# A change to a kernel

A Trainium2 kernel in Tile. Each change is traced through the code before it is run; then its result is given, and at the end why.

## The inputs

From the reference program:

~~~python
D_MODEL = 1024
BATCH = 1
SEQ = 128
DEPTH = 2
DEC_BATCH = 1
DEC_SEQ = 256
PAST_LEN = 128
GRID_W = 64
N_DIR = 2
D_MIX = D_MODEL
GROUP_W = D_MIX // 4
HEAD_DIM = 64
N_HEADS_G = GROUP_W // HEAD_DIM
D_FF = 4 * D_MODEL
MOD_CH = 6
NORM_EPS = 1e-6
LB_FLOOR = 1e-30
RW_LORA_W = 16
RW_LORA_A = 16
RW_LORA_G = 32
RW_GN_EPS = 64e-5
RW_COLS = 3 * GROUP_W + N_DIR * RW_LORA_W + N_DIR * RW_LORA_A + RW_LORA_G
RW_SPLITS = [GROUP_W, 2 * GROUP_W, 3 * GROUP_W, 3 * GROUP_W + N_DIR * RW_LORA_W,
             3 * GROUP_W + N_DIR * RW_LORA_W + N_DIR * RW_LORA_A]
HG_CHUNK = 16
HG_COLS = 5 * GROUP_W
SSD_GROUPS = 2
SSD_STATE = 128
SSD_CHUNK = 64
SS_CONV_CH = GROUP_W + 2 * SSD_GROUPS * SSD_STATE
SS_COLS = GROUP_W + SS_CONV_CH + N_DIR * N_HEADS_G
LRU_C = 8.0
LR_COLS = 2 * GROUP_W
CONV_W = 4
CONV_PAD_L = 2
CONV_PAD_R = 1
P_IN = RW_COLS + HG_COLS + SS_COLS + LR_COLS
kernel_name = 'hybrid_bidir_recurrent_diffusion_step'
_first_inputs = setup_inputs
~~~

The reference program's inputs, by name, type and shape:

~~~text
x_prompt: float32 [1, 128, 1024]
x_sample: float32 [1, 256, 1024]
state_rwkv: float32 [1, 2, 2, 4, 64, 64]
state_hgrn: float32 [1, 2, 2, 4, 64, 64]
state_ssd: float32 [1, 2, 2, 4, 64, 128]
state_lru: float32 [1, 2, 2, 256]
c: float32 [1, 1024]
c_ctx: float32 [1024]
mod_w: float32 [2, 1024, 6144]
mod_b: float32 [2, 6144]
norm_g: float32 [2, 4, 1024]
w_in: float32 [2, 1024, 3688]
w_out: float32 [2, 1024, 1024]
rw_mu: float32 [2, 864]
rw_w0: float32 [2, 2, 256]
rw_w2: float32 [2, 2, 16, 256]
rw_a0: float32 [2, 2, 256]
rw_a2: float32 [2, 2, 16, 256]
rw_g2: float32 [2, 32, 256]
rw_kk: float32 [2, 256]
rw_ka: float32 [2, 256]
rw_rk: float32 [2, 4, 64]
rw_ln_w: float32 [2, 256]
rw_ln_b: float32 [2, 256]
hg_lb: float32 [2, 2, 256]
hg_norm: float32 [2, 256]
ss_conv_w: float32 [2, 4, 768]
ss_conv_b: float32 [2, 768]
ss_dt_bias: float32 [2, 2, 4]
ss_A_log: float32 [2, 2, 4]
ss_D: float32 [2, 4]
ss_norm: float32 [2, 256]
lr_conv_w: float32 [2, 4, 256]
lr_conv_b: float32 [2, 256]
lr_wa: float32 [2, 2, 4, 64, 64]
lr_ba: float32 [2, 2, 256]
lr_wx: float32 [2, 2, 4, 64, 64]
lr_bx: float32 [2, 2, 256]
lr_lam: float32 [2, 2, 256]
mlp_w1: float32 [2, 1024, 4096]
mlp_w2: float32 [2, 4096, 1024]
~~~

## The kernel

This version passes the check below. Parts that the changes do not touch are left out, as marked.

~~~python
import math
from contextlib import ExitStack, contextmanager
import numpy as np
import concourse.bass as bass
import concourse.tile as tile
from concourse import mybir
from concourse._compat import with_exitstack
F32 = mybir.dt.float32
F32R = mybir.dt.float32r
I32 = mybir.dt.int32
AF = mybir.ActivationFunctionType
OP = mybir.AluOpType
AX = mybir.AxisListType
PSUM = bass.MemoryType.PSUM
L = 2
D = 1024
NCTX, NLAT, NT = 128, 256, 384
KT = D // 128
NFF = 32
EPS = 1e-6
GN_EPS = 64e-5
DECAY = math.exp(-0.5)
GELU_C = math.sqrt(2.0 / math.pi)
GAP = 386
NSTASH, HELD, MW = 7, 3, 3
RIGHT = ("hgrn", "ssd", "lru")
ROUND, URGENT, MODS, PSTEP, FIRST = 3000, 24, 0.4, 4, 4
ORD = 9
EARLY, BESIDE = (((0, 1), (0, 2), (1, 0)), ()), (((1, 1), (1, 2)), ())
FRESH = 2
CONV = tuple(range(17, 23)) + (25, 26)
TOK = (0, 130, 258)
LEVELS = (1, 2, 4, 8, 16, 32)
RW0, HG0, SS0, LR0 = 0, 864, 2144, 3176
def _tile_columns():
    r = lambda a, n=128: list(range(a, a + n))
    t = [r(RW0 + 768, 96) + r(SS0 + 1024, 8)]
    t += [r(RW0 + 256), r(RW0 + 384), r(RW0), r(RW0 + 128), r(RW0 + 512), r(RW0 + 640)]
    for p in range(2):
        for part in (2, 3, 0, 1, 4):
            t.append(r(HG0 + part * 256 + p * 128))
    t += [r(SS0 + 256 + 128 * i) for i in range(6)] + [r(SS0 + 128 * i) for i in range(2)]
    t += [r(LR0 + 256 + 128 * i) for i in range(2)] + [r(LR0 + 128 * i) for i in range(2)]
    return t
COLS = _tile_columns()
NTILE = len(COLS)
GROUPS = ("rwkv", "hgrn", "ssd", "lru")
T_HG, T_SS, T_LR = 7, 17, 25
_r = sum((list(range(*{"hgrn": (T_HG, T_SS), "ssd": (T_SS, T_LR), "lru": (T_LR, NTILE)}[k])) for k in RIGHT), [])
ORDER = [0, 1, 3, 5] + _r[:ORD] + [2, 4, 6] + _r[ORD:]
# ... lines 51 to 55 left out
    same = hp == hj
# ... lines 57 to 78 left out
CONST = _constants()
COFF = {}
# ... lines 81 to 84 left out
NCONST = _o
POFF = {}
# ... lines 87 to 92 left out
NPAR = _o
def layout(i):
# ... lines 95 to 117 left out
    for g, nm in enumerate(("lr_wa", "lr_wx")):
# ... lines 119 to 123 left out
    par = np.zeros((L, 128, NPAR), np.float32)
    def put(nm, v):
        off, n = POFF[nm]
        par[:, :, off:off + n] = v
# ... lines 128 to 135 left out
    for nm, src in (("w0", "rw_w0"), ("a0", "rw_a0"), ("kk", "rw_kk"), ("ka", "rw_ka"), ("rk", "rw_rk"),
                    ("lnw", "rw_ln_w"), ("lnb", "rw_ln_b"), ("hgn", "hg_norm"), ("ssn", "ss_norm"),
                    ("scb", "ss_conv_b"), ("lcb", "lr_conv_b"), ("ba", "lr_ba"), ("bx", "lr_bx"),
                    ("lam", "lr_lam"), ("lb", "hg_lb")):
# ... lines 140 to 154 left out
OUTS = {"yp": (NCTX, D), "ys": (NLAT, D), "n_rw": (128, L, 2, 2, 64), "n_hg": (128, L, 2, 2, 64),
        "n_ss": (128, L, 2, 256), "n_lr": (128, L, 2, 2)}
def returned(r):
    rw = r["n_rw"].reshape(2, 64, L, 2, 2, 64).transpose(2, 3, 4, 0, 5, 1).reshape(1, L, 2, 4, 64, 64)
    hg = r["n_hg"].reshape(2, 64, L, 2, 2, 64).transpose(2, 3, 4, 0, 1, 5).reshape(1, L, 2, 4, 64, 64)
    ss = r["n_ss"].transpose(1, 2, 3, 0).reshape(1, L, 2, 4, 64, 128)
    lr = r["n_lr"].transpose(1, 2, 3, 0).reshape(1, L, 2, 256)
    return (r["yp"].reshape(1, NCTX, D), r["ys"].reshape(1, NLAT, D),
            *(np.ascontiguousarray(v) for v in (rw, hg, ss, lr)))
def finished(flow):
    try:
        while True:
            next(flow)
    except StopIteration as e:
        return e.value
class Tensor:
    def __init__(self, tc):
        self.tc, self.engine, self.last = tc, tc.nc.tensor, None
        self.ordered, self.ns = False, 0.0
    def put(self, ins, left, right):
        size = lambda v: math.prod(v.shape[1:])
        if left.dtype == F32R:
            self.ns += 13 + size(right) / 2.4
        elif size(left) == 32:
            self.ns += 250
        elif left.shape[0] == 64:
            self.ns += size(right) * 0.92
        else:
            self.ns += max(224, size(right) * 2.2)
        if self.ordered:
            if self.last is not None:
                self.tc.add_manual_dep(ins.ins, self.last.name, mybir.DependencyInfo(
                    mybir.DependencyClass.NoSync, mybir.DependencyReason.DATA), reason="order of the trace")
            self.last = ins.ins
        return ins
    def matmul(self, out, left, right, **k):
        return self.put(self.engine.matmul(out, left, right, **k), left, right)
    def transpose(self, out, left, right):
        return self.put(self.engine.transpose(out, left, right), left, right)
class Trunk:
    def __init__(self, ctx, tc, a, o):
        self.ctx, self.tc, self.nc, self.a, self.o = ctx, tc, tc.nc, a, o
        nc = tc.nc
        self.T, self.V, self.S, self.G = Tensor(tc), nc.vector, nc.scalar, nc.gpsimd
        pool = lambda name, **k: ctx.enter_context(tc.tile_pool(name=name, **k))
        self.keep = pool("keep", bufs=1)
        self.lay = pool("lay", bufs=1)
        self.wts = pool("wts", bufs=2)
# ... lines 203 to 205 left out
        self.ps = pool("ps", bufs=2, space=PSUM)
        self.n = 0
    def name(self, s):
        self.n += 1
        return f"{s}_{self.n}"
    BANKS = {"pj": 2, "md": 1, "r0": 1, "r1": 1, "r2": 1, "h": 2}
    def bank(self, tag=None):
        if tag is None:
            tag = self.ring[0]
            self.ring.append(self.ring.pop(0))
        return self.ps.tile([128, 512], F32, tag=tag, bufs=self.BANKS[tag], name=self.name(tag))
    def small(self, n, tag, dt=F32, bufs=None):
        k = {} if bufs is None else {"bufs": bufs}
        return self.tiny.tile([128, n], dt, tag=tag, name=self.name(tag), **k)
    def c(self, nm):
        o, n = COFF[nm]
        return self.cst[:, o:o + n]
    def p(self, nm, i=None, n=1):
        o, w = POFF[nm]
        if i is None:
            return self.par[self.l][:, o:o + w]
        return self.par[self.l][:, o + i:o + i + n]
    def rsqrt(self, m, n, tag):
        V = self.V
# ... lines 230 to 233 left out
        V.tensor_scalar(b, m.bitcast(I32), 1, None, op0=OP.logical_shift_right)
        V.tensor_scalar(y.bitcast(I32), b, -1.0, float(0x5F3759DF), op0=OP.mult, op1=OP.add)
        V.tensor_scalar(mh, m, -0.5, None, op0=OP.mult)
        for _ in range(3):
# ... lines 238 to 244 left out
    def start(self):
        nc, a = self.nc, self.a
        self.cst = self.keep.tile([128, NCONST], F32, name="cst")
        nc.sync.dma_start(self.c("ident"), a["cst"][:, 0:128])
        self.par = [self.keep.tile([128, NPAR], F32, name=f"par{l}") for l in range(L)]
        self.csil = self.keep.tile([128, KT, 32], F32, name="csil")
        cond = self.lay.tile([128, KT, 32], F32, tag="row", name="cond")
        nc.sync.dma_start(cond, a["cond"])
        self.home = [a["xp"], a["xs"][0:128], a["xs"][128:256]]
        sg = self.lay.tile([128, KT, 32], F32, tag="mb", name="condsg")
        self.S.activation(sg, cond, AF.Sigmoid)
        self.V.tensor_mul(self.csil, cond, sg)
        self.onec = self.c("ones")[:, 0:1]
        self.pick = self.keep.tile([128, 16], F32R, name="pick")
        h = self.begin()
        self.reset = self.keep.tile([128, NT], F32, name="reset")
        self.G.memset(self.reset, 1.0)
        self.G.memset(self.reset.rearrange("p (c t) -> p c t", t=64)[:, :, 0], 0.0)
        return h
    def begin(self):
        nc, a, V, T = self.nc, self.a, self.V, self.T
        h = self.split_buffers()
        scale, sh = (self.lay.tile([128, KT, 2], F32, tag=t, name=self.name(t)) for t in ("scale", "sh"))
        W, nk = D // 2, KT // 2
        with self.tc.tile_pool(name="first", bufs=1) as pool, self.tc.tile_pool(name=self.name("np"), bufs=2) as self.np:
            ws, mbs, xs = [], [], []
            for f in range(2):
                for k in range(KT):
                    w = pool.tile([128, 2, W], F32, tag=f"w{f}_{k}", name=self.name("w"))
                    src = a["mod_w"][0, k * 128:k * 128 + 128, W * f:]
                    nc.sync.dma_start(w, bass.AP(tensor=src.tensor, offset=src.offset, ap=[[6 * D, 128], [D, 2], [1, W]]))
                    ws.append(w)
                    if f == 0 and k == 0:
                        for l in range(L):
                            nc.sync.dma_start(self.par[l], a["par"][l])
                    if f == 0 and k % 2 and k < 7:
                        t = k // 2
                        x = pool.tile([128, D], F32, tag=f"x{t}", name=self.name("x"))
                        nc.sync.dma_start(x, self.home[t])
                        xs.append(x)
                    if k == 5:
                        mb = self.np.tile([64, W], F32, tag="mb", name=self.name("mb"))
                        src = a["mod_b"][0]
                        nc.sync.dma_start(mb, bass.AP(tensor=src.tensor, offset=src.offset + W * f,
                                                      ap=[[D, 2], [0, 32], [1, W]]))
                        mbs.append(mb)
            banks = {t: [self.bank(b) for b in bs] for t, bs in enumerate((("r0", "r1"), ("r2", "h"), ("h", "md")))}
            self.parameters()
            for t in range(3):
                self.turn_over(xs[t], banks[t])
            for f in range(2):
                ps = self.bank("pj")
                for k in range(KT):
                    for i in range(2):
                        T.matmul(ps[32 * i:32 * i + 32, :W], self.csil[:, k, :], ws[f * KT + k][:, i, :],
                                 start=k == 0, stop=k == KT - 1)
                row = self.np.tile([64, W], F32, tag="row", name=self.name("row"))
                V.tensor_add(row, ps[0:64, :W], mbs[f])
                pt = self.bank("pj")
                for q in range(nk):
                    T.transpose(pt[:, q * 64:q * 64 + 64], row[:, q * 128:q * 128 + 128], self.c("ident")[0:64, 0:64])
                v = pt[:, 0:64 * nk].rearrange("p (q i r) -> p q i r", q=nk, i=2)
                ks = slice(nk * f, nk * f + nk)
                self.S.activation(sh[:, ks, :], v[:, :, 0, 0:2], AF.Copy)
                off = POFF["g1"][0] + nk * f
                V.scalar_tensor_tensor(scale[:, ks, :], v[:, :, 1, 0:2], 1.0,
                                       self.par[0][:, off:off + nk, None].to_broadcast([128, nk, 2]), op0=OP.add, op1=OP.mult)
                for t in range(3):
                    self.modulate(t, ks, banks[t], *h, scale, sh)
        return h
    def state(self, nm, sh):
        t = self.mp.tile([128] + sh, F32, tag=nm, name=self.name(nm))
        self.nc.sync.dma_start(t, self.a[nm][:, self.l])
        return t
    def unit(self, src, pool=None, bufs=2):
        raw = self.wts.tile([128, 1024], F32, tag="raw", name=self.name("raw"), bufs=2)
        self.nc.sync.dma_start(raw, src)
        return self.split_tile(pool or self.wts, "w", raw, 1024, bufs)
    def prepare(self, srcs):
        self.fresh = [self.unit(src, self.ahead, FRESH) for src in srcs]
    def rows_steps(self, w, h, last=None):
        ps = self.bank("pj")
        (whi, wlo), (hhi, hlo) = w, h
        steps = [(w, x, k) for k in range(KT) for w, x in ((whi, hhi), (whi, hlo), (wlo, hhi))]
        cuts = [lambda v: v]
        if last is not None:
            others = slice(0, 3, 2) if last == 1 else slice(0, 2)
            cuts = [lambda v, s=s: v.rearrange("p (t c) -> p t c", t=3)[:, s, :] for s in (others, slice(last, last + 1))]
        for cut in cuts:
            out = cut(ps[:, :NT])
            for i, (w, x, k) in enumerate(steps):
                self.T.matmul(out, w[:, k * 128:k * 128 + 128], cut(x[:, k, :]), start=i == 0, stop=i == 3 * KT - 1)
                if cut is cuts[-1] and i % PSTEP == PSTEP - 1 and i < 3 * KT - 1:
                    yield
        return ps
    def rows_by_tokens(self, w, h, last):
        return finished(self.rows_steps(w, h, last))
    def projection(self, l, n, h):
        early = l and n in ORDER[:FRESH]
        w = self.fresh.pop(0) if early else self.unit(self.a["win"][l, n])
        ps = yield from self.rows_steps(w, h, 2 if early else None)
        t = self.stash.tile([128, GAP + 3], F32, tag="st", name=self.name("st"), bufs=NSTASH)
        if n in CONV:
            for c0, c1 in ((0, 2), (130, 132), (388, 389)):
                self.G.memset(t[:, c0:c1], 0.0)
            self.S.activation(t[:, 2:130], ps[:, :128], AF.Copy)
            self.S.activation(t[:, 132:388], ps[:, 128:NT], AF.Copy)
        else:
            self.S.activation(t[:, :NT], ps[:, :NT], AF.Copy)
        self.made[n] = t
        self.turns.append(n)
        yield
    def tokens_by_cols(self, acc, w, x, t, first, last):
        (whi, wlo), (xh, xl) = w, x
        s = slice(t * 128, t * 128 + 128)
        for a, ww, st, sp in ((xh, whi, first, False), (xh, wlo, False, False), (xl, whi, False, last)):
            for n in range(2):
                self.T.matmul(acc[n], a[:, s], ww[:, n * 512:n * 512 + 512], start=st, stop=sp)
    def accumulate(self, acc, parts, first, held=0, pool=None):
        n = len(parts) - held
        for i, (src, x) in enumerate(parts[:n]):
            w = self.unit(src)
            for t in range(3):
                self.tokens_by_cols(acc[t], w, x, t, first and i == 0, False)
        kept = [(self.unit(src, *((pool, held - 2) if i < held - 2 else ())), x) for i, (src, x) in enumerate(parts[n:])]
        def finish(t):
            for i, (w, x) in enumerate(kept):
                self.tokens_by_cols(acc[t], w, x, t, first and i + n == 0, i == held - 1)
            return acc[t]
        return finish
    def modulation(self, l, g, hold, pool, bank="md", bufs=MW):
        nc, a = self.nc, self.a
        ps = self.bank(bank)
        mb = self.lay.tile([128, 512], F32, tag="mb", name=self.name("mb"))
        src = a["mod_b"][l]
        nc.sync.dma_start(mb, bass.AP(tensor=src.tensor, offset=src.offset + 2048 * g,
                                      ap=[[512, 4], [0, 32], [1, 512]]))
        for k in range(KT):
            w = []
            for q in range(2):
                w.append(pool.tile([128, 2, 512], F32, tag="mw", name=self.name("mw"), bufs=bufs))
                c = 2048 * g + 1024 * q
                nc.sync.dma_start(w[q].rearrange("p j c -> p (j c)"), a["mod_w"][l, k * 128:k * 128 + 128, c:c + 1024])
            for j in range(4):
                self.T.matmul(ps[32 * j:32 * j + 32, :], self.csil[:, k, :], w[j // 2][:, j % 2, :], start=k == 0, stop=k == KT - 1)
            if k < KT - 1:
                yield
        row = self.lay.tile([128, 512], F32, tag="row", name=self.name("row"))
        self.V.tensor_add(row, ps, mb)
        def put(nm, t, j):
            hold[nm] = self.tc.dram_tile([2, D], F32, name=self.name(nm))
            for jj in range(2):
                nc.sync.dma_start(hold[nm][:, 512 * jj:512 * jj + 512], t[32 * (j + jj):32 * (j + jj) + 2, :])
        def scaled(nm, j, gi, plus):
            gp = self.lay.tile([128, 512], F32, tag="mb", name=self.name("gp"))
            src = a["norm_g"][l, gi]
            r = slice(32 * j, 32 * j + 64)
            nc.sync.dma_start(gp[r, :], bass.AP(tensor=src.tensor, offset=src.offset, ap=[[512, 2], [0, 32], [1, 512]]))
            self.V.scalar_tensor_tensor(gp[r, :], row[r, :], plus, gp[r, :], op0=OP.add, op1=OP.mult)
            put(nm, gp, j)
        if g == 0:
            put("sh1", row, 0)
            scaled("sc1", 2, 0, 1.0)
        elif g == 1:
            scaled("g1", 0, 1, 0.0)
            put("sh2", row, 2)
        else:
            scaled("sc2", 0, 2, 1.0)
            scaled("g2", 2, 3, 0.0)
        yield
    def inverse_rms(self, halves):
        acc = self.small(2, "nacc", bufs=6)
        for i, v in enumerate(halves):
            junk = self.np.tile([128, 512], F32, tag="junk", name=self.name("junk"), bufs=1)
            self.S.activation(junk, v, AF.Square, scale=1.0 / 32, accum_out=acc[:, i:i + 1])
        V = self.V
        m, mh, y, t = (self.small(1, n, bufs=6) for n in ("nm", "nh", "ny", "nt"))
        V.tensor_scalar(m, acc[:, 0:1], EPS, None, op0=OP.add)
        self.S.activation(y, acc[:, 1:2], AF.Sqrt, bias=m)
        V.tensor_scalar(mh, acc[:, 1:2], m, -0.5, op0=OP.add, op1=OP.mult)
        V.reciprocal(y, y)
        V.scalar_tensor_tensor(t, y, mh, y, op0=OP.mult, op1=OP.mult)
        V.scalar_tensor_tensor(y, t, 1.5, y, op0=OP.add, op1=OP.mult)
        return y
    def split_buffers(self):
        return tuple(self.hp.tile([128, KT, NT], F32R, tag=t, name=self.name(t)) for t in ("hhi", "hlo"))
    def turn_over(self, x, banks):
        r = self.inverse_rms([x[:, 512 * n:512 * n + 512] for n in range(2)])
        diag = self.np.tile([128, 128], F32, tag="diag", name=self.name("diag"))
        self.V.tensor_scalar(diag, self.c("ident"), r, None, op0=OP.mult)
        for k in range(KT):
            c = slice(k % 4 * 128, k % 4 * 128 + 128)
            self.T.matmul(banks[k // 4][:, c], x[:, k * 128:k * 128 + 128], diag, start=True, stop=True)
    def modulate(self, t, ks, banks, hhi, hlo, scale, sh):
        j = 0 if t == 0 else 1
        s = slice(t * 128, t * 128 + 128)
        h = self.np.tile([128, ks.stop - ks.start, 128], F32, tag="h", name=self.name("h"), bufs=3)
        for k in range(ks.start, ks.stop):
            pt = banks[k // 4][:, k % 4 * 128:k % 4 * 128 + 128]
            self.S.activation(hhi[:, k, s], pt, AF.Identity, bias=sh[:, k, j:j + 1], scale=scale[:, k, j:j + 1])
            self.V.tensor_scalar(h[:, k - ks.start, :], pt, scale[:, k, j:j + 1], sh[:, k, j:j + 1], op0=OP.mult, op1=OP.add)
        self.V.tensor_sub(hlo[:, ks, s], h, hhi[:, ks, s].bitcast(F32))
    def prenorm(self, x, t, pt, hhi, hlo, scale, sh):
        j = 0 if t == 0 else 1
        halves = [x[:, 512 * q:512 * q + 512] for q in range(2)]
        for q in range(2):
            pick = self.pick[:, 8 * j + 4 * q:8 * j + 4 * q + 4, None].to_broadcast([128, 4, 128])
            self.T.matmul(pt[q], sh, pick, start=True, stop=False)
        xs = []
        for q in range(2):
            xs.append(self.np.tile([128, 512], F32, tag=f"xs{q}", name=self.name("xs"), bufs=1))
            (self.G if q else self.V).tensor_mul(xs[q], halves[q], scale[:, j, 512 * q:512 * q + 512])
        r = self.inverse_rms(halves)
        diag = self.np.tile([128, 128], F32, tag="diag", name=self.name("diag"))
        self.V.tensor_scalar(diag, self.c("ident"), r, None, op0=OP.mult)
        s = slice(t * 128, t * 128 + 128)
        for q in range(2):
            for i in range(4):
                c = slice(i * 128, i * 128 + 128)
                self.T.matmul(pt[q][:, c], xs[q][:, c], diag, start=False, stop=i == 3)
            k = slice(4 * q, 4 * q + 4)
            v = pt[q].rearrange("p (k t) -> p k t", k=4)
            self.S.activation(hhi[:, k, s], v, AF.Copy)
            self.V.tensor_sub(hlo[:, k, s], v, hhi[:, k, s].bitcast(F32))
    def postnorm(self, x, acc, gate, t):
        j = 0 if t == 0 else 1
        ys = []
        for n in range(2):
            y = self.np.tile([128, 512], F32, tag="pn", name=self.name("pn"), bufs=3)
            self.V.tensor_mul(y, acc[n], gate[:, j, 512 * n:512 * n + 512])
            ys.append(y)
        r = self.inverse_rms(acc)
        for n in range(2):
            v = x[:, 512 * n:512 * n + 512]
            self.V.scalar_tensor_tensor(v, ys[n], r, v, op0=OP.mult, op1=OP.add)
    def acc_banks(self, tags):
        return [[self.bank(b) for b in bs] for bs in tags]
    def split_tile(self, pool, tag, v, n, bufs=1):
        hi = pool.tile([128, n], F32R, tag=tag + "h", name=self.name(tag + "h"), bufs=bufs)
        lo = pool.tile([128, n], F32R, tag=tag + "l", name=self.name(tag + "l"), bufs=bufs)
        self.S.activation(hi, v, AF.Copy)
        self.V.tensor_sub(lo, v, hi.bitcast(F32))
        return hi, lo
    def mlp(self, l, h, fp, held, pool, tags, beside):
        a, acc = self.a, None
        for half in range(2):
            parts = []
            for f in range(NFF // 2):
                n = half * 16 + f
                w = self.fresh.pop(0) if n < FRESH else self.unit(a["w1"][l, n])
                ps = self.rows_by_tokens(w, h, 1 if n < FRESH else None)
                r = fp.tile([128, NT], F32, tag="relu", name=self.name("relu"), bufs=2)
                self.S.activation(r, ps[:, :NT], AF.Relu)
                self.V.tensor_mul(r, r, r)
                parts.append((a["w2"][l, n], self.split_tile(fp, f"f{f}", r, NT)))
                next(beside, None)
            for _ in beside:
                pass
            acc = acc or self.acc_banks(tags)
            finish = self.accumulate(acc, parts, half == 0, half * held, pool)
        return finish
    @contextmanager
    def residual(self, gate, then, order, side="left", bufs=3):
        nc = self.nc
        rows = lambda v: bass.AP(tensor=v.tensor, offset=v.offset, ap=[[0, 128], [D, 2], [1, D]])
        with self.tc.tile_pool(name=self.name("np"), bufs=2, side=side, reuse_waits="tile") as self.np:
            home, queue, x = self.home, list(order), {}
            def load():
                t = queue.pop(0)
                x[t] = self.np.tile([128, D], F32, tag="x", name=self.name("x"), bufs=bufs)
                nc.sync.dma_start(x[t], home[t])
            for _ in range(bufs):
                load()
            g = self.np.tile([128, 2, D], F32, tag="gate", name=self.name("gate"), bufs=1)
            nc.sync.dma_start(g, rows(gate))
            if then:
                self.home = [self.tc.dram_tile([128, D], F32, name=self.name("xd")) for t in range(3)]
                h = self.split_buffers()
                scale = self.np.tile([128, 2, D], F32, tag="scale", name=self.name("scale"), bufs=1)
                nc.sync.dma_start(scale, rows(then[1]))
                raw, sh = (self.np.tile([128, 128], dt, tag=t, name=self.name(t), bufs=1) for t, dt in (("shr", F32), ("sh", F32R)))
                self.G.memset(raw, 0.0)
                for r in (0, 32):
                    nc.sync.dma_start(raw[r:r + 2 * KT], then[0].rearrange("j (k c) -> (j k) c", c=128))
                self.S.activation(sh, raw, AF.Copy)
                self.V.tensor_sub(sh[32:64], raw[32:64], sh[32:64].bitcast(F32))
            else:
                self.home, h = [self.o["yp"], self.o["ys"][0:128], self.o["ys"][128:256]], None
            def step(t, acc, tags):
                self.postnorm(x[t], acc, g, t)
                for c in [slice(0, D)] if then else [slice(0, 512), slice(512, D)]:
                    nc.sync.dma_start(self.home[t][:, c], x[t][:, c])
                if then:
                    self.prenorm(x[t], t, [self.bank(b) for b in tags], *h, scale, sh)
                if queue:
                    load()
            yield step, h
    def layer(self, l, h):
        a = self.a
        self.l = l
        self.lora = None
        pool = lambda nm, side="left": self.tc.tile_pool(name=f"{nm}{l}", bufs=1, side=side, reuse_waits="tile")
        with pool("mo") as self.mo:
            h = self.mixers(l, h)
        with pool("ff") as fp, pool("kf", "right") as kf, ExitStack() as more:
            beside = iter(())
            if BESIDE[l]:
                beside = self.modulations(BESIDE[l], more.enter_context(pool("mf", "right")), 8)
            tags = ("r0", "r1"), ("r2", "h"), ("h", "md")
            finish = self.mlp(l, h, fp, HELD, kf, tags, beside)
            then = None
            if l + 1 < L:
                self.prepare(a["win"][l + 1, n] for n in ORDER[:FRESH])
                self.l, n = l + 1, self.mods[l + 1]
                then = n["sh1"], n["sc1"]
            with self.residual(self.mods[l]["g2"], then, range(3), bufs=2) as (step, h):
                for t in range(3):
                    step(t, finish(t), tags[t])
        return h
    def run(self):
        self.mods = [{} for _ in range(L)]
        h = self.start()
        for l in range(L):
            h = self.layer(l, h)
    def softplus(self, x, n, tag):
        V = self.V
        y, t, q = (self.small(n, tag + k) for k in ("y", "t", "q"))
        V.tensor_scalar(t, x, -1.0, None, op0=OP.mult)
        V.tensor_tensor(t, t, x, op=OP.max)
        self.S.activation(y, t, AF.Exp, scale=-1.0)
        V.tensor_scalar(t, y, 2.0, None, op0=OP.add)
# ... lines 576 to 581 left out
        V.scalar_tensor_tensor(q, q, 1.0, y, op0=OP.add, op1=OP.mult)
        V.tensor_scalar(t, x, 0.0, None, op0=OP.max)
        V.scalar_tensor_tensor(q, q, 2.0, t, op0=OP.mult, op1=OP.add)
        return q
    def parameters(self):
        V, S = self.V, self.S
        keep = lambda n, nm: self.keep.tile([128, n], F32, name=nm)
        par = lambda l, nm: self.par[l][:, POFF[nm][0]:POFF[nm][0] + POFF[nm][1]]
        self.spn, self.aneg, self.kab = [], [], []
        for l in range(L):
            x = self.small(4, "px")
            V.tensor_scalar(x, par(l, "lam"), -1.0, None, op0=OP.mult)
            t = keep(4, f"spn{l}")
            V.tensor_scalar(t, self.softplus(x, 4, "sp"), -8.0, None, op0=OP.mult)
            self.spn.append(t)
# ... lines 597 to 626 left out
    def mt(self, shape, tag, bufs=1, dt=F32):
        return self.mp.tile(shape, dt, tag=tag, name=self.name(tag), bufs=bufs)
    def conv(self, x, w, b, out):
        self.S.activation(out, x[:, 0:GAP], AF.Identity, bias=b, scale=w[0])
        for j in range(1, 4):
            self.V.scalar_tensor_tensor(out, x[:, j:j + GAP], w[j], out, op0=OP.mult, op1=OP.add)
    def lru(self, l):
        V, S, T = self.V, self.S, self.T
# ... lines 635 to 641 left out
        yb = out = self.mo.tile([128, 2, NT], F32, tag="o_lr", name=self.name("o_lr"))
# ... lines 643 to 661 left out
        V.scalar_tensor_tensor(t, r, 1.0, t, op0=OP.add, op1=OP.mult)
# ... lines 663 to 682 left out
        V.tensor_scalar(y2, y2, 0.044715, 1.0, op0=OP.mult, op1=OP.add)
        V.tensor_mul(y2, y2, yb)
        S.activation(y2, y2, AF.Tanh, scale=GELU_C)
        V.scalar_tensor_tensor(yb, y2, 1.0, yb, op0=OP.add, op1=OP.mult)
# ... lines 687 to 693 left out
    def heads(self, out, lhsT, rhs, start=True, stop=True):
        for r in (slice(0, 64), slice(64, 128)):
            self.T.matmul(out[r], lhsT[r], rhs[r], start=start, stop=stop)
    def flips(self, out, z):
        for r in (slice(0, 64), slice(64, 128)):
            self.T.matmul(out[r], z[r], self.c("stack")[r], start=True, stop=True)
    def lora_tile(self):
        if self.lora is None:
            self.lora = self.rwkv_shift(0, (yield from self.need(0)), self.mo.tile([128, NT], F32, tag="lora", name=self.name("lora")))
            self.S.activation(self.lora[0:32, :], self.lora[0:32, :], AF.Tanh)
            self.S.activation(self.lora[64:96, :], self.lora[64:96, :], AF.Sigmoid)
        return self.lora
    def shift_parameters(self):
        V = self.V
        self.omu, self.mua, self.mub = self.small(7, "omu"), self.small(3, "mua"), self.small(3, "mub")
        V.tensor_scalar(self.omu, self.p("mu"), -1.0, 1.0, op0=OP.mult, op1=OP.add)
        for j, n in enumerate((4, 2, 6)):
            V.tensor_mul(self.mua[:, j:j + 1], self.p("mu", n), self.c("mix")[:, j:j + 1])
            V.tensor_sub(self.mub[:, j:j + 1], self.p("mu", n), self.mua[:, j:j + 1])
    def channel_rms(self, vs, sqt):
        T = self.T
# ... lines 715 to 730 left out
    def ssd(self, l):
        V, S, T = self.V, self.S, self.T
# ... lines 733 to 786 left out
        out = self.mo.tile([128, 2, NT], F32, tag="o_ss", name=self.name("o_ss"))
# ... lines 788 to 799 left out
        def state_change(d, i):
            xw = self.mt([128, 4, 64], "sxw")
            V.tensor_mul(xw, xt[i].rearrange("p (h e) -> p h e", h=4),
                         w4[:, d, i, :, None].to_broadcast([128, 4, 64]))
            yield 1
            ps = self.bank()
            for g in range(2):
                T.matmul(ps[:, g * 128:g * 128 + 128], bt[i][:, g * 128:g * 128 + 128],
                         xw[:, 2 * g:2 * g + 2, :], start=True, stop=True)
            return ps
# ... lines 810 to 878 left out
    def hgrn(self, l):
        V, S, T, G = self.V, self.S, self.T, self.G
# ... lines 881 to 884 left out
        W = 2 * (NT + 32)
        def across(z, d, n, o=0):
            return z[:, o:o + 2 * n].rearrange("p (i x) -> p i x", i=2)[:, :, 0:d]
        def sides(z, h, lo=0, hi=NT):
            v = across(z, hi, NT + h)[:, :, lo:hi]
            return v.rearrange("p i (b u t) -> p b i u t", u=2, t=h)[:, :, :, 0, :]
        out = self.mo.tile([128, 2, NT], F32, tag="o_hg", name=self.name("o_hg"))
        os, gs = [out[:, p, :] for p in range(2)], []
        for p in range(2):
            F, K, Q = (self.mt([128, W], n) for n in ("hF", "hK", "hQ"))
# ... lines 895 to 996 left out
    def rwkv_shift(self, n, raw, out):
        V = self.V
        raw = raw[:, :NT]
        V.tensor_scalar(out, raw, self.omu[:, n:n + 1], None, op0=OP.mult)
        mu = self.p("mu", n)
        first = {2: 1, 4: 0, 6: 2}.get(n)
        ma = mu if first is None else self.mua[:, first:first + 1]
        mb = None if first is None else self.mub[:, first:first + 1]
        c = lambda z, a, b: z[:, a:b]
        g = lambda z, a, b: z[:, NCTX:].rearrange("p (r w) -> p r w", w=64)[:, :, a:b]
        def add(kind, m):
            o, i = {"prev": (c(out, 1, 128), c(raw, 0, 127)), "next": (c(out, 0, 127), c(raw, 1, 128)),
                    "left": (g(out, 1, 64), g(raw, 0, 63)), "right": (g(out, 0, 63), g(raw, 1, 64)),
                    "up": (c(out, 192, 384), c(raw, 128, 320)), "down": (c(out, 128, 320), c(raw, 192, 384))}[kind]
            V.scalar_tensor_tensor(o, i, m, o, op0=OP.mult, op1=OP.add)
# ... lines 1012 to 1017 left out
    def rwkv(self, l):
        V, S, T, G, nc = self.V, self.S, self.T, self.G, self.nc
# ... lines 1020 to 1024 left out
        la = yield from self.lora_tile()
        def lora(slot, p, t=slice(0, NT)):
            r = slice(32 * (slot // 2), 32 * (slot // 2) + 32)
            c = (slot % 2) * 256 + p * 128
            ps = self.bank()
            ps = ps[:, :t.stop - t.start]
            T.matmul(ps, lw[r, c:c + 128], la[r, t], start=True, stop=True)
            return ps
        out = self.outs["rwkv"] = self.mo.tile([128, 2, NT], F32, tag="o_rw", name=self.name("o_rw"))
# ... lines 1034 to 1036 left out
        def vecs(p, d):
            v = yield from self.rwkv_vectors(l, p, d, lora, ready[p], ks[p])
            self.scans[p, d] = v, ready[p][4], s0[:, d, p, :], y[p], nst[:, d, p, :]
# ... lines 1040 to 1056 left out
    def rwkv_inputs(self, p):
        V, S, T = self.V, self.S, self.T
# ... lines 1059 to 1061 left out
        for n, nm in ((1 + p, "k"), (3 + p, "r"), (5 + p, "v")):
# ... lines 1063 to 1071 left out
        ps = self.bank()
# ... lines 1073 to 1076 left out
        ps = self.bank()
# ... lines 1078 to 1085 left out
        ps = self.bank()
# ... lines 1087 to 1090 left out
    def rwkv_bonus(self, p, ready, ks):
        kt, rt, vt, kk, vc = ready
        b = self.mt([128, NT], "rb", 3)
        self.V.scalar_tensor_tensor(b, rt, self.p("rk", p), ks, op0=OP.mult, op1=OP.mult)
        yield 1
        ps = self.bank()
        self.T.matmul(ps[:, :NT], self.c("bd"), b, start=True, stop=True)
        self.V.tensor_mul(vt, vt, ps[:, :NT])
    def rwkv_output(self, p, lora, bonus, ytok, out, g=None):
        V, S, T = self.V, self.S, self.T
# ... lines 1101 to 1106 left out
        V.tensor_reduce(sm, y, axis=AX.X, op=OP.add)
        V.scalar_tensor_tensor(y, sm[:, :, None].to_broadcast([128, n, 64]), -1.0 / 64, y, op0=OP.mult, op1=OP.add)
        S.activation(sq, y, AF.Square)
        V.tensor_reduce(vr, sq, axis=AX.X, op=OP.add)
# ... lines 1111 to 1114 left out
        ps = self.bank()
# ... lines 1116 to 1122 left out
    def rwkv_vectors(self, l, p, d, lora, ready, ks):
        V, S, G = self.V, self.S, self.G
# ... lines 1125 to 1130 left out
        V.tensor_tensor_scan(seq, self.reset, seq, 0.0, op0=OP.mult, op1=OP.add)
# ... lines 1132 to 1142 left out
    def rwkv_thread(self, w):
        while self.groups:
            p, d, g = self.groups.pop(0)
            yield lambda: (p, d) in self.scans
            yield from self.rwkv_group(w, p, d, g)
    def rwkv_group(self, w_, p, d, g):
        V, S, T = self.V, self.S, self.T
        vecs, vc, s0, y, nst = self.scans[p, d]
        vc, y = vc[:, 2 * g:2 * g + 2, :], y[:, 2 * g:2 * g + 2, :]
        before = {0: None, 1 + d: s0}
# ... lines 1153 to 1165 left out
        ps, pt = self.bank(), self.bank()
# ... lines 1167 to 1180 left out
        first = self.c("fb"[d] + "1").rearrange("p (x t) -> p x t", x=2)
# ... lines 1182 to 1249 left out
        ps = self.bank()
# ... lines 1251 to 1263 left out
    def projections(self, l, h):
        order = list(ORDER)
        while order:
            while len(self.turns) >= NSTASH and self.turns[-NSTASH] not in self.taken:
                yield False
            n = order.pop(0)
            if l == 0 and n == ORDER[2]:
                self.nc.sync.dma_start(self.cst[:, 128:], self.a["cst"][:, 128:])
                self.S.activation(self.pick, self.c("pick"), AF.Copy)
            for _ in self.projection(l, n, h):
                yield True
    def modulations(self, parts, pool, bufs=MW):
        for k, g in parts:
            for _ in self.modulation(k, g, self.mods[k], pool, bufs=bufs):
                yield True
    def need(self, n):
        yield lambda: n in self.made
        self.taken.add(n)
        return self.made[n]
    def mixers(self, l, h):
        self.outs, self.made, self.turns, self.taken = {}, {}, [], set()
        self.scans, self.scanned, self.left = {}, set(), {}
        self.groups = [(p, d, g) for p in range(2) for d in range(2) for g in ((0, 2, 1) if d else (0, 1, 2))]
        self.ring = ["r0", "r1", "r2", "h", "h"] + ([] if EARLY[l] else ["md"])
        pool = lambda nm, side: self.tc.tile_pool(name=f"{nm}{l}", bufs=1, side=side, reuse_waits="tile")
        def right():
            for nm in RIGHT:
                with pool(nm, "right") as self.mp:
                    self.outs[nm] = yield from getattr(self, nm)(l)
        with pool("st", "left") as self.stash, pool("rwkv", "left") as rwkv, ExitStack() as aside:
            mods = aside.enter_context(pool("mod", "right"))
            flow = {"proj": self.projections(l, h), "mods": self.modulations(EARLY[l], mods)}
            lanes = {"t0": self.rwkv_thread(0), "t1": self.rwkv_thread(1), "t2": self.rwkv_thread(2),
                     "rwkv": self.rwkv(l), "right": right()}
            room, kind, waits = dict.fromkeys(lanes, rwkv), dict.fromkeys(lanes, 0), {}
            self.T.ordered = True
            def visit(k):
                if k in waits and not waits[k]():
                    return False
                self.mp = room.get(k)
                try:
                    while True:
                        step = next(lanes[k])
                        if not callable(step):
                            waits.pop(k, None)
                            kind[k] = step
                            break
                        waits[k] = step
                        if not step():
                            break
                except StopIteration:
                    del lanes[k]
                room[k] = self.mp
                return True
            def supply(f, goal, most=1 << 30):
                n = 0
                while self.T.ns < goal and n < most and next(flow[f], False):
                    n += 1
                return n
            supply("proj", self.T.ns + 1e9, FIRST * 24 // PSTEP)
            n, tail, made = 0, None, 0
            while lanes:
# ... lines 1326 to 1340 left out
                if tail is None:
                    made += supply("mods", begin + ROUND if n * MODS > made else 0, 1)
                    got = supply("proj", begin + ROUND)
                    if "right" in waits:
                        got += supply("proj", begin + 1e9, URGENT // PSTEP - got)
                    assert seen or got, (l, n, list(lanes))
# ... lines 1347 to 1350 left out
    def tail(self, l):
        a, m = self.a, self.mods[l]
        tags, tiles = (("pj", "pj"), ("h", "h"), ("md", "r2")), (0, 2, 1)
        acc = self.acc_banks(tags)
        def split(v, n):
            hi, lo = (self.stash.tile([128, GAP + 3], F32, tag="st", name=self.name("o"), bufs=NSTASH)[:, :n].bitcast(F32R)
                      for _ in range(2))
            self.S.activation(hi, v, AF.Copy)
            self.V.tensor_sub(lo, v, hi.bitcast(F32))
            return hi, lo
# ... lines 1361 to 1371 left out
        self.T.ordered = False
        w = self.unit(a["wout"][l, 1])
        with self.residual(m["g1"], (m["sh2"], m["sc2"]), tiles, "right", 2) as (step, self.normed):
# ... lines 1375 to 1380 left out
def trunk_kernel(ctx, tc, a, o):
    Trunk(ctx, tc, a, o).run()
def build(shapes):
    import concourse.bacc as bacc
    nc = bacc.Bacc("TRN2", target_bir_lowering=False, num_devices=1, dynamic_dma_scratch_size=1024)
    a = {k: nc.dram_tensor(f"in_{k}_dram", s, F32, kind="ExternalInput").ap() for k, s in shapes.items()}
    o = {k: nc.dram_tensor(f"out_{k}_dram", s, F32, kind="ExternalOutput").ap() for k, s in OUTS.items()}
    with tile.TileContext(nc) as tc:
        trunk_kernel(tc, a, o)
    return nc
def kernel(**inputs):
    from concourse.bass_utils import run_bass_kernel_spmd
    arrays = layout(inputs)
    nc = build({k: v.shape for k, v in arrays.items()})
    r = run_bass_kernel_spmd(nc, [{f"in_{k}_dram": v for k, v in arrays.items()}], core_ids=[0])
    return returned({k: r.results[0][f"out_{k}_dram"] for k in OUTS})
~~~

## The check

Each version is built for the chip and then run in the instruction-level simulator with its race detector on. The run must end, and the outputs must be finite and agree with the reference within bounds. A version can fail by a data race, a semaphore race, a deadlock, NaN or inf, wrong values, a read of memory that it has not written, or a refusal by the build. The simulator fills memory that was never written with NaN and refuses most reads of bytes that still belong to an earlier tile. Tile gives a tile its slot at its first write; tiles of one tag take their slots in the order in which the code first writes them, while other ready work may be reordered; a deadlock over slots is found when the kernel is built.

## Change 1, to the kernel above

~~~diff
--- before.py
+++ after.py
@@ -26,7 +26,9 @@
 RIGHT = ("hgrn", "ssd", "lru")
 ROUND, URGENT, MODS, PSTEP, FIRST = 3000, 24, 0.4, 4, 4
 ORD = 9
-EARLY, BESIDE = (((0, 1), (0, 2), (1, 0)), ()), (((1, 1), (1, 2)), ())
+NAMES = ("sh1", "sc1", "g1", "sh2", "sc2", "g2")
+EARLY, BESIDE = (((0, 2, 512), (0, 4, 256)), ()), (((1, 2, 512),), ())
+SUMS = ((1, 0), (1, 1), (0, 5), (1, 4)), ((1, 5),)
 FRESH = 2
 CONV = tuple(range(17, 23)) + (25, 26)
 TOK = (0, 130, 258)
@@ -255,6 +257,9 @@
         self.S.activation(sg, cond, AF.Sigmoid)
         self.V.tensor_mul(self.csil, cond, sg)
         self.onec = self.c("ones")[:, 0:1]
+        self.unit1 = self.keep.tile([128, 64], F32, name="unit1")
+        self.G.memset(self.unit1, 0.0)
+        self.G.memset(self.unit1[:, 31:32], 1.0)
         self.pick = self.keep.tile([128, 16], F32R, name="pick")
         h = self.begin()
         self.reset = self.keep.tile([128, NT], F32, name="reset")
@@ -360,58 +365,77 @@
         for a, ww, st, sp in ((xh, whi, first, False), (xh, wlo, False, False), (xl, whi, False, last)):
             for n in range(2):
                 self.T.matmul(acc[n], a[:, s], ww[:, n * 512:n * 512 + 512], start=st, stop=sp)
-    def accumulate(self, acc, parts, first, held=0, pool=None):
+    def accumulate(self, acc, parts, first, held=0, pool=None, along=iter(())):
         n = len(parts) - held
         for i, (src, x) in enumerate(parts[:n]):
             w = self.unit(src)
             for t in range(3):
                 self.tokens_by_cols(acc[t], w, x, t, first and i == 0, False)
+            next(along, None)
         kept = [(self.unit(src, *((pool, held - 2) if i < held - 2 else ())), x) for i, (src, x) in enumerate(parts[n:])]
         def finish(t):
             for i, (w, x) in enumerate(kept):
                 self.tokens_by_cols(acc[t], w, x, t, first and i + n == 0, i == held - 1)
             return acc[t]
         return finish
-    def modulation(self, l, g, hold, pool, bank="md", bufs=MW):
-        nc, a = self.nc, self.a
-        ps = self.bank(bank)
-        mb = self.lay.tile([128, 512], F32, tag="mb", name=self.name("mb"))
-        src = a["mod_b"][l]
-        nc.sync.dma_start(mb, bass.AP(tensor=src.tensor, offset=src.offset + 2048 * g,
-                                      ap=[[512, 4], [0, 32], [1, 512]]))
+    def modulation(self, l, v, W, hold, pool, bufs=MW):
+        ps = self.bank("md")[:, :W]
+        mb = self.modulation_bias(l, v, W)
         for k in range(KT):
             w = []
-            for q in range(2):
-                w.append(pool.tile([128, 2, 512], F32, tag="mw", name=self.name("mw"), bufs=bufs))
-                c = 2048 * g + 1024 * q
-                nc.sync.dma_start(w[q].rearrange("p j c -> p (j c)"), a["mod_w"][l, k * 128:k * 128 + 128, c:c + 1024])
+            for q in range(W // 256):
+                w.append(pool.tile([128, 1024], F32, tag="mw", name=self.name("mw"), bufs=bufs))
+                c = 1024 * (v + q)
+                self.nc.sync.dma_start(w[q], self.a["mod_w"][l, k * 128:k * 128 + 128, c:c + 1024])
             for j in range(4):
-                self.T.matmul(ps[32 * j:32 * j + 32, :], self.csil[:, k, :], w[j // 2][:, j % 2, :], start=k == 0, stop=k == KT - 1)
+                q, c = divmod(j * W, 1024)
+                self.T.matmul(ps[32 * j:32 * j + 32, :], self.csil[:, k, :], w[q][:, c:c + W], start=k == 0, stop=k == KT - 1)
             if k < KT - 1:
                 yield
-        row = self.lay.tile([128, 512], F32, tag="row", name=self.name("row"))
+        self.modulated(l, v, W, hold, ps, mb)
+        yield
+    def modulation_sums(self, l, v, hold, pool, bufs=3):
+        V, T, W = self.V, self.T, 256
+        mb = self.modulation_bias(l, v, W)
+        acc = pool.tile([128, 2, 1024], F32, tag="ma", name=self.name("ma"), bufs=2)
+        for k in range(KT):
+            w = pool.tile([128, 1024], F32, tag="ms", name=self.name("ms"), bufs=bufs)
+            self.nc.sync.dma_start(w, self.a["mod_w"][l, k * 128:k * 128 + 128, 1024 * v:1024 * v + 1024])
+            for r in range(2):
+                c = self.csil[:, k, r:r + 1]
+                if k:
+                    V.scalar_tensor_tensor(acc[:, r, :], w, c, acc[:, r, :], op0=OP.mult, op1=OP.add)
+                else:
+                    V.tensor_scalar(acc[:, r, :], w, c, None, op0=OP.mult)
+                if r == 0 or k < KT - 1:
+                    yield
+        ps = self.bank("pj")[:, :W]
+        for j in range(4):
+            for r in range(2):
+                T.matmul(ps[32 * j:32 * j + 32, :], self.unit1[:, 31 - r:63 - r], acc[:, r, j * W:j * W + W], start=r == 0, stop=r == 1)
+        self.modulated(l, v, W, hold, ps, mb)
+        yield
+    def modulation_bias(self, l, v, W):
+        mb = self.lay.tile([128, 512], F32, tag="mb", name=self.name("mb"))[:, :W]
+        src = self.a["mod_b"][l]
+        self.nc.sync.dma_start(mb, bass.AP(tensor=src.tensor, offset=src.offset + 1024 * v, ap=[[W, 4], [0, 32], [1, W]]))
+        return mb
+    def modulated(self, l, v, W, hold, ps, mb):
+        nc, a = self.nc, self.a
+        row = self.lay.tile([128, 512], F32, tag="row", name=self.name("row"))[:, :W]
         self.V.tensor_add(row, ps, mb)
-        def put(nm, t, j):
+        n = 1024 // W
+        for q in range(W // 256):
+            nm, j, t = NAMES[v + q], q * n, row
+            r = slice(32 * j, 32 * (j + n))
+            if nm[:2] != "sh":
+                t = self.lay.tile([128, 512], F32, tag="mb", name=self.name("gp"))[:, :W]
+                src = a["norm_g"][l, {"sc1": 0, "g1": 1, "sc2": 2, "g2": 3}[nm]]
+                nc.sync.dma_start(t[r, :], bass.AP(tensor=src.tensor, offset=src.offset, ap=[[W, n], [0, 32], [1, W]]))
+                self.V.scalar_tensor_tensor(t[r, :], row[r, :], 1.0 if nm[:2] == "sc" else 0.0, t[r, :], op0=OP.add, op1=OP.mult)
             hold[nm] = self.tc.dram_tile([2, D], F32, name=self.name(nm))
-            for jj in range(2):
-                nc.sync.dma_start(hold[nm][:, 512 * jj:512 * jj + 512], t[32 * (j + jj):32 * (j + jj) + 2, :])
-        def scaled(nm, j, gi, plus):
-            gp = self.lay.tile([128, 512], F32, tag="mb", name=self.name("gp"))
-            src = a["norm_g"][l, gi]
-            r = slice(32 * j, 32 * j + 64)
-            nc.sync.dma_start(gp[r, :], bass.AP(tensor=src.tensor, offset=src.offset, ap=[[512, 2], [0, 32], [1, 512]]))
-            self.V.scalar_tensor_tensor(gp[r, :], row[r, :], plus, gp[r, :], op0=OP.add, op1=OP.mult)
-            put(nm, gp, j)
-        if g == 0:
-            put("sh1", row, 0)
-            scaled("sc1", 2, 0, 1.0)
-        elif g == 1:
-            scaled("g1", 0, 1, 0.0)
-            put("sh2", row, 2)
-        else:
-            scaled("sc2", 0, 2, 1.0)
-            scaled("g2", 2, 3, 0.0)
-        yield
+            for i in range(n):
+                nc.sync.dma_start(hold[nm][:, W * i:W * i + W], t[32 * (j + i):32 * (j + i) + 2, :])
     def inverse_rms(self, halves):
         acc = self.small(2, "nacc", bufs=6)
         for i, v in enumerate(halves):
@@ -485,7 +509,7 @@
         self.S.activation(hi, v, AF.Copy)
         self.V.tensor_sub(lo, v, hi.bitcast(F32))
         return hi, lo
-    def mlp(self, l, h, fp, held, pool, tags, beside):
+    def mlp(self, l, h, fp, held, pool, tags, beside, room, sums):
         a, acc = self.a, None
         for half in range(2):
             parts = []
@@ -498,10 +522,15 @@
                 self.V.tensor_mul(r, r, r)
                 parts.append((a["w2"][l, n], self.split_tile(fp, f"f{f}", r, NT)))
                 next(beside, None)
+                if half or f:
+                    next(sums, None)
             for _ in beside:
                 pass
+            room.close()
             acc = acc or self.acc_banks(tags)
-            finish = self.accumulate(acc, parts, half == 0, half * held, pool)
+            finish = self.accumulate(acc, parts, half == 0, half * held, pool, sums)
+        for _ in sums:
+            pass
         return finish
     @contextmanager
     def residual(self, gate, then, order, side="left", bufs=3):
@@ -547,11 +576,11 @@
         with pool("mo") as self.mo:
             h = self.mixers(l, h)
         with pool("ff") as fp, pool("kf", "right") as kf, ExitStack() as more:
-            beside = iter(())
-            if BESIDE[l]:
-                beside = self.modulations(BESIDE[l], more.enter_context(pool("mf", "right")), 8)
+            mf, half = more.enter_context(pool("mf", "right")), more.enter_context(ExitStack())
+            beside = self.modulations(BESIDE[l], half.enter_context(pool("mg", "right")), 8)
+            sums = (step for k, v in SUMS[l] for step in self.modulation_sums(k, v, self.mods[k], mf))
             tags = ("r0", "r1"), ("r2", "h"), ("h", "md")
-            finish = self.mlp(l, h, fp, HELD, kf, tags, beside)
+            finish = self.mlp(l, h, fp, HELD, kf, tags, beside, half, sums)
             then = None
             if l + 1 < L:
                 self.prepare(a["win"][l + 1, n] for n in ORDER[:FRESH])
@@ -1273,8 +1302,8 @@
             for _ in self.projection(l, n, h):
                 yield True
     def modulations(self, parts, pool, bufs=MW):
-        for k, g in parts:
-            for _ in self.modulation(k, g, self.mods[k], pool, bufs=bufs):
+        for k, v, W in parts:
+            for _ in self.modulation(k, v, W, self.mods[k], pool, bufs):
                 yield True
     def need(self, n):
         yield lambda: n in self.made
~~~

### Trace

1. The diff in order.
 - Constants: `NAMES` and `SUMS` are new; `EARLY` and `BESIDE` entries become `(layer, v, W)`.
 - `start`: `unit1`, [128, 64] F32 in `keep`, memset to 0 with column 31 set to 1.
 - `accumulate`: an `along` generator is advanced once per unit.
 - `modulation`: split by `v` and `W`; bank "md", pool tag "mw" as [128, 1024].
 - `modulation_sums`: new; tags "ma" (2 slots) and "ms" (3 slots), bank "pj", bias from `modulation_bias`.
 - `modulation_bias` and `modulated`: tags "mb" and "row" of pool `lay`, DRAM tiles in `hold`.
 - `mlp`: takes `room` and `sums`, advances `sums` when `half or f`, closes `room` after `beside`.
 - `layer`: pool "mf" for the sums, "mg" for `beside`, inside an inner ExitStack.
 - `modulations`: passes `k, v, W`.

2. Coverage of names. `EARLY[0]` is (0,2,512) and (0,4,256), which makes g1, sh2 and sc2 of layer 0. `BESIDE[0]` is ((1,2,512),), which makes g1 and sh2 of layer 1. `SUMS[0]` makes sh1 and sc1 of layer 1, g2 of layer 0 and sc2 of layer 1; `SUMS[1]` makes g2 of layer 1. The loop `for _ in sums: pass` drains before `layer` reads `self.mods[l]["g2"]` and `n["sh1"]`, so every name exists before its read.

3. Indices in `modulation`. For W=512, `W // 256` is 2 and q=0,1 load columns 1024*(2+q). With j=0..3, `divmod(j * 512, 1024)` gives (0,0), (0,512), (1,0), (1,512). For W=256, j=3 gives (0,768). Bias offset 1024*v with steps [W,4] covers 4W elements. In `modulated`, n is 2 for W=512, and q=0,1 use rows 0..63 and 64..127; for W=256 n is 4 and rows are 0..127. All agree.

4. Reduction by `unit1`. For r=0 the slice 31:63 has its one in column 0; for r=1, 30:62 has it in column 1. So the left operand sends the partition sum of `acc[:, r]` to output row r of each 32-row strip and adds zeros elsewhere. `start=r == 0, stop=r == 1` makes each strip a group of its own, in its own quadrant. The Trainium skill's PSUM page clears written bits per bank and per quadrant, so the four strips do not disturb each other. `csil[:, k, r:r + 1]` is a [128, 1] F32 scalar, legal for VectorE.

5. Space. In layer 0's first half, "ff" holds 16 × 2 × 1.5 + 3 = 51 KiB, "kf" 8, "mf" 3×4 + 2×8 = 28, "mg" 8×4 = 32: 119 KiB. Before the change the residual stage held 51 + 8 + 32 plus about 38 KiB of its own pool, 129 KiB. The new stage is below that; the residual stage now has 28 in place of 32. The right stack opens kf, mf, mg and closes mg first, so the order is last-in first-out. The second `room.close()` has nothing left to close. `keep` grows by 256 bytes; the mixer total cannot be formed from the printed lines.

6. PSUM. `beside` takes "md", and is drained before `acc_banks`. The sums take "pj" only at their end, with the matmuls and the add traced together. No bank is held across a yield by the sums.

7. Pool `lay`. It is `self.lay = pool("lay", bufs=1)`, and neither "mb" nor "row" is given `bufs`. Each therefore has one slot. Two generators now use them interleaved, so their tiles are listed for layer 0, half 0.
 - f=0: `next(beside, None)` enters `modulation(1, 2, 512)`. `modulation_bias` writes mb#1 by DMA, k=0 is traced, yield. `half or f` is 0, so `sums` does not move.
 - f=1: `beside` does k=1. `next(sums, None)` enters `modulation_sums(1, 0)`; its first act is `mb = self.modulation_bias(l, v, W)`, which writes mb#2 by DMA.
 - f=2..6: `beside` does k=2..6, `sums` traces steps on "ms" and "ma".
 - f=7: `beside` does k=7 and runs `modulated`: `self.V.tensor_add(row, ps, mb)` writes row#1 and reads mb#1; then for nm = g1, `t = self.lay.tile(..., tag="mb", ...)` is mb#3, filled from `norm_g` by DMA, and the scalar_tensor_tensor reads `row[r, :]` of row#1 with mb#3.
 - The sums for (1,0) need 16 advances (two per k, the last carrying `modulated`). f=1..15 gives 15; the sixteenth is in `accumulate`. There `tensor_add` writes row#2 and reads mb#2.

8. Does the mb#2 wait alone block? mb#2 needs mb#1 released, which needs the add into row#1. That add needs only the "md" sums, mb#1 and the row slot, none of which depends on mb#2. That wait closes.

9. Does mb#3 get its slot? Its first write follows mb#2's in code, and tiles of one tag are first written in that order. So mb#3 waits for mb#2 to be released. The only reader of mb#2 is the add `tensor_add(row, ps, mb)` that writes row#2.

10. Can that add run? Its output row#2 needs the single "row" slot, held by row#1. Row#1 is released after its readers: the scalar_tensor_tensor for g1 and the sh2 stores. The g1 instruction has mb#3 as an operand, so it needs the `norm_g` DMA into mb#3, which needs mb#3's slot. The chain is: mb#3 waits for mb#2; mb#2 waits for the add into row#2; row#2 waits for row#1; row#1 waits for the g1 multiply; the g1 multiply waits for mb#3. It is a cycle.

11. Could a reorder avoid it? Putting mb#3 ahead of mb#2 would break the first-write order of the tag. Writing row#2 ahead of row#1 would break it too. The earlier version traced its modulations one after another through `for k, g in parts`, so a bias tile was always read before the next "mb" tile was written; two live generators remove that property.

12. Remaining places. In layer 1 `beside` is empty, so its sums run alone and no such interleaving arises. The later sums of layer 0 run after `beside` ends, one after another, and are free of the cycle. `along=iter(())` as a default is an exhausted iterator and harmless.

13. Weighing. Indices, banks, names and space close. The ring over the one-slot "mb" and "row" tags in layer 0's MLP does not depend on timing; it follows from trace order f=0, f=1, f=7. The forecast is a deadlock over slots, expected to be found when the kernel is built.

Verdict before the run: it deadlocks (chance of passing: 4 in 100).

### Result

The version deadlocked.

~~~text
DeadlockException: Deadlock detected!
Tile gp_1176_5893 (needed by I-5894, InstDMACopy from kernel.py::434) is waiting for a slot of tag 'mb' of pool 'lay' (bufs=1); all of that tag's slots are held by mb_1116_5600.
Tile x_1538_7845 (needed by I-7846, InstDMACopy from kernel.py::544) is waiting for a slot of tag 'x' of pool 'np_1505' (bufs=2); all of that tag's slots are held by x_1506_7748, x_1507_7750.
Tile row_1250_6266 (needed by I-6267, InstTensorTensor from kernel.py::426) is waiting for a slot of tag 'row' of pool 'lay' (bufs=1); all of that tag's slots are held by row_1175_5891.
Tile wh_1336_6810 (needed by I-6812, InstActivation from kernel.py::509) is waiting for a slot of tag 'wh' of pool 'wts' (bufs=2); all of that tag's slots are held by wh_1319_6727, wh_1329_6771.
Tile pj_1321_6731 (needed by I-6732, InstMatmult from kernel.py::193) is waiting for a slot of tag 'pj' of pool 'ps' (bufs=2); all of that tag's slots are held by pj_1249_6257, pj_1314_6706.
Tile raw_1350_6888 (needed by I-6889, InstDMACopy from kernel.py::326) is waiting for a slot of tag 'raw' of pool 'wts' (bufs=2); all of that tag's slots are held by raw_1335_6808, raw_1343_6849.
If the tiles on a line above must be live at the same time, raise bufs= for their tag or give some of them another tag.
  line 1423, in kernel: nc = build({k: v.shape for k, v in arrays.items()})
  line 1417, in build: with tile.TileContext(nc) as tc:
~~~

## Trying a fix

Step 10 of the trace found this cycle: gp_1176 is its mb#3, mb_1116 its mb#2, row_1250 its row#2 and row_1175 its row#1. The early bias load in `modulation_sums` sets it off; that load must follow `beside`'s last "mb" tile.

~~~diff
--- before.py
+++ after.py
@@ -397,5 +397,4 @@
     def modulation_sums(self, l, v, hold, pool, bufs=3):
         V, T, W = self.V, self.T, 256
-        mb = self.modulation_bias(l, v, W)
         acc = pool.tile([128, 2, 1024], F32, tag="ma", name=self.name("ma"), bufs=2)
         for k in range(KT):
@@ -410,4 +409,5 @@
                 if r == 0 or k < KT - 1:
                     yield
+        mb = self.modulation_bias(l, v, W)
         ps = self.bank("pj")[:, :W]
         for j in range(4):
~~~

The modulation ends at f=7, with its bias and gp tiles traced before the first sums reach their sixteenth advance in `accumulate`. Each later bias, row and gp then comes without a yield between them, so the "mb" and "row" waits run one way. No byte or bank is added. The waits on "x", "wh", "pj" and "raw" should be consequences. The remaining risk is a second fault behind the deadlock, such as a race or wrong values in the untested sums. Chance of passing: 88 in 100.

The patched version passed the check.

The run confirms that moving the bias load cures the deadlock and that no second fault fails the check; the patched version was not run on a chip. The fix relies on the sixteenth advance coming after the one modulation of `beside` has traced `modulated`, at f=7. "that load must follow `beside`'s last "mb" tile" is too strong: a slot of its own would also break the cycle.

## Why change 1 failed

The deciding rule is the stated one: tiles of one tag are first written in code order, and `self.lay = pool("lay", bufs=1)` gives "mb" and "row" one slot each.

On a chip. The build stops while the instructions are being ordered, so no program exists and nothing reaches a chip.

The trace in hindsight. The forecast was right, by the true cause; steps 7 to 10 decided it. Recounting gives 15 yields in `modulation_sums` before `modulated`, 15 advances in f=1..15, and 119 KiB in the first half, as stated. Step 1's "advanced once per unit" is loose, since the held units of `accumulate` do not advance `along`, but nothing depends on it. Step 5 left the mixer total unformed; the patched version, with the same `unit1` tile, shows that this growth fits. The result bears out step 11: reordering did not escape the cycle.

To carry over. When a change interleaves two generators that share single-slot tags, list the first writes of each tag in trace order across both, and check that no slot one holds across a yield is needed by the other for work that its release waits for.
